# A change to a kernel

A Trainium2 kernel in raw Bass. Each change is traced through the code before it is run; then its result is given, and at the end why.

## The inputs

From the reference program:

~~~python
D_MODEL = 1024
BATCH = 1
SEQ = 512
DEPTH = 2
N_MIXERS = 2
CHUNK = 128
GMLP_WIDTH = D_MODEL
GMLP_GROUPS = 8
GMLP_GROUP_DIM = GMLP_WIDTH // GMLP_GROUPS
RWKV_HEAD = 64
RWKV_HEADS = D_MODEL // RWKV_HEAD
DECAY_LORA = 64
AAA_LORA = 64
MV_LORA = 32
GATE_LORA = 160
D_FF = 4 * D_MODEL
N_A = (DEPTH + 1) // 2
N_B = DEPTH // 2
N_VRES = max(N_B - 1, 0)
ALPHA = (2.0 * DEPTH) ** 0.25
BETA = (8.0 * DEPTH) ** -0.25
LN_EPS = 1e-5
GN_EPS = 64e-5
kernel_name = 'hybrid_gmlp_rwkv7_deepnorm_trunk'
~~~

The reference program's inputs, by name, type and shape:

~~~text
x: float32 [1, 512, 1024]
ln1_g: float32 [2, 1024]
ln1_b: float32 [2, 1024]
ln2_g: float32 [2, 1024]
ln2_b: float32 [2, 1024]
ffn_w1: float32 [2, 1024, 4096]
ffn_w2: float32 [2, 4096, 1024]
gm_w_in: float32 [1, 1024, 2048]
gm_vn_g: float32 [1, 1024]
gm_vn_b: float32 [1, 1024]
gm_ws: float32 [1, 8, 128, 128]
gm_bs: float32 [1, 8, 128]
gm_w_out: float32 [1, 1024, 1024]
rw_mu: float32 [1, 6, 1024]
rw_w_rkv: float32 [1, 3, 1024, 1024]
rw_w0: float32 [1, 1024]
rw_w1: float32 [1, 1024, 64]
rw_w2: float32 [1, 64, 1024]
rw_a0: float32 [1, 1024]
rw_a1: float32 [1, 1024, 64]
rw_a2: float32 [1, 64, 1024]
rw_g1: float32 [1, 1024, 160]
rw_g2: float32 [1, 160, 1024]
rw_k_k: float32 [1, 1024]
rw_k_a: float32 [1, 1024]
rw_r_k: float32 [1, 16, 64]
rw_gn_g: float32 [1, 1024]
rw_gn_b: float32 [1, 1024]
rw_w_o: float32 [1, 1024, 1024]
rw_v0: float32 [0, 1024]
rw_v1: float32 [0, 1024, 32]
rw_v2: float32 [0, 32, 1024]
~~~

## The kernel

This version passes the check below. Parts that the changes do not touch are left out, as marked.

~~~python
import math
from contextlib import ExitStack
import concourse.bass as bass
from concourse import mybir
P = 128
SLOTS = 4
LN_EPS = 1e-5
GN_EPS = 64e-5
BASE = 8
LEVELS = (8, 16, 32, 64)
ALU = mybir.AluOpType
ACT = mybir.ActivationFunctionType
# ... lines 13 to 30 left out
def trunk(nc, x, ln1_g, ln1_b, ln2_g, ln2_b, ffn_w1, ffn_w2, gm_w_in, gm_vn_g, gm_vn_b, gm_ws, gm_bs,
          gm_w_out, rw_mu, rw_w_rkv, rw_w0, rw_w1, rw_w2, rw_a0, rw_a1, rw_a2, rw_g1, rw_g2, rw_k_k,
          rw_k_a, rw_r_k, rw_gn_g, rw_gn_b, rw_w_o, out):
    _, S, D = x.shape
    depth, _, FF = ffn_w1.shape
    GROUPS = gm_ws.shape[1]
    TT, KT, FT = S // P, D // P, FF // P
    ALPHA = (2.0 * depth) ** 0.25
    HALF = D // 2
    HEADS, N = rw_r_k.shape[1:]
    LORA, GLORA = rw_w1.shape[2], rw_g1.shape[2]
# ... lines 42 to 45 left out
    assert (S, D, HALF) == (512, 1024, 512) and GROUPS == KT and HH * N == HALF
# ... lines 47 to 52 left out
    stream = [("v", "rows", KT, rows(gm_w_in[0], D)), ("u", "columns", KT, columns(gm_w_in[0][:, 0:D])),
              ("gm_out", "rows", KT, rows(gm_w_out[0])),
              ("up0", "columns", FT, columns(ffn_w1[0])), ("down0", "rows", FT, rows(ffn_w2[0])),
              ("key", "rows", KT, rows(rw_w_rkv[0, 1])), ("receptance", "rows", KT, rows(rw_w_rkv[0, 0])),
              ("value", "rows", KT, rows(rw_w_rkv[0, 2])), ("rw_out", "rows", KT, rows(rw_w_o[0])),
              ("up1", "columns", FT, columns(ffn_w1[1])), ("down1", "rows", FT, rows(ffn_w2[1]))]
# ... lines 59 to 61 left out
    first_slab, first_act, at, act_at = {}, {}, 0, 0
    for name, kind, count, _ in stream:
        first_slab[name] = at
        at += count
        if kind == "rows":
            first_act[name] = act_at
            act_at += count
    with ExitStack() as ctx:
# ... lines 70 to 85 left out
        a_hi = sb("a_hi", [P, SLOTS, S], F32R)
# ... lines 87 to 92 left out
        big = sb("big", [P, FT, S])
# ... lines 94 to 100 left out
        v_tok = sb("v_tok", [P, TT, D], at=place["big"])
        uT = sb("uT", [P, KT, S], at=place["big"] + 16384)
        gatedT = sb("gatedT", [P, KT, S], at=place["big"] + 32768)
        ws_in = sb("ws_in", [P, GROUPS, P], at=place["big"] + 49152)
        wsT = sb("wsT", [P, GROUPS, P], at=place["big"] + 53248)
        bs_all = sb("bs_all", [P, GROUPS, P], at=place["big"] + 57344)
# ... lines 107 to 114 left out
        cursor[:] = place["big"] + (FT * S - 4 * D) * 4, place["gains"]
        k_k, k_a, r_k = (over(name, [P, D]) for name in ("k_k", "k_a", "r_k"))
# ... lines 117 to 122 left out
        cursor[:] = place["xT_hi"], place["k_k"]
        lw1 = over("lw1", [P, KT, LORA])
        la1 = over("la1", [P, KT, LORA])
        lg1 = over("lg1", [P, KT, GLORA])
        lw2 = over("lw2", [LORA + 1, D])
        la2 = over("la2", [LORA + 1, D])
        lg2 = over("lg2", [P, D])
        lg2b = over("lg2b", [GLORA - P, D])
        assert cursor[0] <= place["big"]
        low_w = over("low_w", [LORA + 1, S])
        low_a = over("low_a", [LORA + 1, S])
        low_g = over("low_g", [P, S])
        low_gb = over("low_gb", [GLORA - P, S])
# ... lines 136 to 139 left out
        cursor[:] = place["xT_hi"], place["k_k"]
# ... lines 141 to 167 left out
        yT = sb("yT", [P, KT, S], at=place["big"])
        gn = sb("gn", [P, 2, D], at=place["gains"])
# ... lines 170 to 189 left out
        bank = [ctx.enter_context(nc.psum_tensor(f"bank{b}", [P, S], F32)) for b in range(8)]
        raw_in = [sem(f"raw_in{j}") for j in range(SLOTS)]
        w_hi_ready, w_lo_ready, slab_used = sem("w_hi_ready"), sem("w_lo_ready"), sem("slab_used")
        a_hi_ready, a_lo_ready = sem("a_hi_ready"), sem("a_lo_ready")
        tile_summed = sem("tile_summed")
        bank_read = sem("bank_read")
# ... lines 196 to 200 left out
        var_ready, std_ready, x_ready, v_ready = sem("var_ready"), sem("std_ready"), sem("x_ready"), sem("v_ready")
        mixed, gated = sem("mixed"), sem("gated")
        dve_done, pool_done = sem("dve_done"), sem("pool_done")
        stored = sem("stored")
        lora_in, rw_in, gn_in = sem("lora_in"), sem("rw_in"), sem("gn_in")
        lora_mixed, lora_used, lora_summed, low_ready = sem("lora_mixed"), sem("lora_used"), sem("lora_summed"), sem("low_ready")
# ... lines 207 to 230 left out
        def steps(engine, iteration):
            iteration(Step(0, 0), None, Step(0, 1))
            with engine.Fori(0, (STEPS - 2) // 2) as i:
# ... lines 234 to 238 left out
        def _(sp):
            sp.dma_start(x_tok[:], x[0].rearrange("(t p) n -> p t n", p=P)).then_inc(x_in, 16)
            def load(name, source, i, j):
                n0 = first_slab[name]
                if n0 + j >= SLOTS or not isinstance(i, int) or i > 0:
                    sp.wait_ge(w_lo_ready, i * SLOTS + (n0 + j - SLOTS + 1))
                dst = raw[:, j, :]
                if dict((s[0], s[1]) for s in stream)[name] == "columns":
                    dst = dst.rearrange("p (k c) -> p k c", c=P)
                sp.dma_start(dst, source(i * SLOTS + j)).then_inc(raw_in[j], 16)
            def load_early(t, half):
                sp.dma_start(early[:, half, :, :],
                             proj[0:4, t, :, half * HALF:(half + 1) * HALF].rearrange("u p n -> p u n")
                             ).then_inc(early_in[half], 16)
            def load_late(t, half):
                sp.dma_start(late[:, half, :, :],
                             proj[4:6, t, :, half * HALF:(half + 1) * HALF].rearrange("u p n -> p u n")
                             ).then_inc(late_in[half], 16)
            for name, _, count, source in stream:
                if count == KT:
                    for i in range(count // SLOTS):
                        for j in range(SLOTS):
                            if (name, i, j) == ("rw_out", 0, 1):
                                for z in range(2):
                                    sp.wait_ge(stage_out[z], 16 * 5 * TT // 2)
                                load_early(0, 0)
                                load_early(0, 1)
                                for z in range(2):
                                    sp.wait_ge(stage_out[z], 16 * 6 * TT // 2)
                                load_late(0, 0)
                                load_late(0, 1)
                                with sp.Fori(1, TT) as t:
                                    for half in range(2):
                                        sp.wait_ge(bonus_ready, t * 2 + (half - 1))
                                        load_early(t, half)
                                        sp.wait_ge(late_used, t * 2 + (half - 1))
# ... lines 275 to 282 stand in the diff
            sp.dma_start(out[0].rearrange("(t p) n -> p t n", p=P), x_tok[:]).then_inc(stored, 16)
            sp.wait_ge(stored, 16)
        @block.gpsimd
        def _(pool):
            nc.gpsimd.memset(ident[:], 0.0).then_inc(pool_done, 1)
            pool.wait_ge(pool_done, 1)
            nc.gpsimd.affine_select(out=ident[:], in_=ident[:], compare_op=ALU.not_equal, fill=1.0, base=0,
                                    pattern=[[-1, P]], channel_multiplier=1).then_inc(ident_ready, 1)
            pool.wait_ge(ws_arrived, 16)
            nc.gpsimd.affine_select(out=ws_in[:], in_=ws_in[:], compare_op=ALU.is_ge, fill=0.0, base=0,
                                    pattern=[[0, GROUPS], [-1, P]], channel_multiplier=1).then_inc(ws_masked, 1)
            def low_weights(i, j):
                pool.wait_ge(w_hi_ready, i * SLOTS + (j + 1))
                nc.gpsimd.tensor_tensor(w_lo[:, j, :], raw[:, j, :], w_hi[:, j, :].bitcast(F32),
                                        ALU.subtract).then_inc(w_lo_ready, 1)
            def low_groups(first, end):
                with pool.Fori(first, end) as i:
                    for j in range(SLOTS):
                        low_weights(i, j)
            low_groups(0, first_slab["key"] // SLOTS)
            pool.wait_ge(squared, FT + 2)
# ... lines 304 to 331 left out
            low_groups(first_slab["key"] // SLOTS, first_slab["rw_out"] // SLOTS)
            pool.wait_ge(gn_in, 32)
            pool.wait_ge(rw_in, 48)
# ... lines 335 to 346 left out
            def scale_k(n):
                now, gain = early[:, n.half], k_a[:, n.half * HALF:(n.half + 1) * HALF]
# ... lines 349 to 357 left out
            def bonus_terms(n):
# ... lines 359 to 364 left out
                nc.gpsimd.tensor_tensor(rk[:], rk[:], r_k[:, col], ALU.mult).then_inc(rk_ready, 1)
            def finish(s):
# ... lines 367 to 380 left out
                link(3, nc.gpsimd.tensor_tensor(yc[:], yc[:], gn[:, 0, col], ALU.mult))
                link(4, nc.gpsimd.tensor_tensor(yc[:], yc[:], gn[:, 1, col], ALU.add))
# ... lines 383 to 396 left out
            pool.wait_ge(a_lo_ready, first_act["value"] + KT)
            scale_k(Step(0, 0))
            pool.wait_ge(slab_used, first_slab["rw_out"])
# ... lines 400 to 402 left out
            low_groups(first_slab["rw_out"] // SLOTS, SLABS // SLOTS)
        @block.scalar
        def _(act):
            nc.scalar.dma_start(ws_in[:], gm_ws[0].rearrange("g t s -> t g s")).then_inc(ws_arrived, 16)
            nc.scalar.dma_start(mu_rows[:], rw_mu[0].rearrange("m (k p) -> (m k) p", p=P)).then_inc(mu_in, 16)
            nc.scalar.dma_start(bs_all[:], gm_bs.partition_broadcast(P).rearrange("p a g t -> p (a g) t")
                                ).then_inc(bs_arrived, 16)
            def load_gains(q, g, b):
                if q:
                    act.wait_ge(x_ready if q > 1 else v_ready, max(q - 1, 1) * TT)
                nc.scalar.dma_start(gains[:, 0, :], g.partition_broadcast(P).rearrange("p a n -> p (a n)")
                                    ).then_inc(gains_in, 16)
                nc.scalar.dma_start(gains[:, 1, :], b.partition_broadcast(P).rearrange("p a n -> p (a n)")
                                    ).then_inc(gains_in, 16)
            def round_weights(i, j, n0):
                n0, j = n0 + j // SLOTS * SLOTS, j % SLOTS
                act.wait_ge(raw_in[j], i * 16 + 16 * (n0 // SLOTS + 1))
                if not isinstance(i, int) or n0 + i * SLOTS >= SLOTS:
                    act.wait_ge(slab_used, i * SLOTS + (n0 + j - SLOTS + 1))
                nc.scalar.activation(w_hi[:, j, :], raw[:, j, :], ACT.Copy).then_inc(w_hi_ready, 1)
            AHEAD = 2
            def ahead(i, j, n0):
# ... lines 425 to 443 stand in the diff
                for j in range(AHEAD, SLOTS):
                    ahead(count // SLOTS - 1, j, first_slab[name])
            def turned(times, t, rounded=False):
                for h in range(2):
                    b = 2 * t + h
                    act.wait_ge(x_turned, times * 2 * TT + b + 1)
                    dst = (xT_hi[:, 4 * h:4 * h + 4, t * P:(t + 1) * P] if rounded
                           else xT[:, 4 * h:4 * h + 4, PAD + t * P:PAD + (t + 1) * P])
                    nc.scalar.activation(dst, bank[b][:].rearrange("p (k t) -> p k t", t=P), ACT.Copy
                                         ).then_inc(xT_ready, 1)
            def std_of(norm, t):
                act.wait_ge(var_ready, norm * TT + t + 1)
                nc.scalar.activation(std[:], mean_var[:, 1:2], ACT.Sqrt).then_inc(std_ready, 1)
            def finish_norm(name, count, norm, times, rounded=False):
                for t in range(TT):
                    if t == TT - 1:
                        next_weights(name, count)
# ... lines 461 to 464 left out
                if rounded:
                    for j in range(SLOTS - AHEAD, SLOTS):
                        round_weights(count // SLOTS, j, first_slab[name])
# ... lines 468 to 475 left out
            for h in range(2):
                act.wait_ge(wsT_summed, h + 1)
                nc.scalar.activation(wsT[:, 4 * h:4 * h + 4, :], bank[6 + h][:].rearrange("p (g t) -> p g t", t=P),
                                     ACT.Copy).then_inc(wsT_ready, 1)
            act.wait_ge(mu_turned, 1)
            nc.scalar.activation(mu[:].rearrange("p m k -> p (m k)"), bank[5][:, 0:6 * KT], ACT.Copy
                                 ).then_inc(mu_ready, 1)
            act.wait_ge(xT_ready, 2 * TT)
            row_product("v", KT, lambda k: xT[:, k, PAD:])
            for t in range(TT):
                if t < TT - 1:
                    act.wait_ge(tile_summed, t + 1)
                else:
                    next_weights("v", KT)
                    act.wait_ge(slab_used, first_slab["u"])
                for h in range(2):
                    nc.scalar.activation(v_tok[:, t, h * HALF:(h + 1) * HALF], bank[2 * t + h][:], ACT.Gelu
                                         ).then_inc(v_read, 1)
            for f in range(KT):
                n0 = first_slab["u"]
                ahead(f // SLOTS, f % SLOTS, n0)
                if f in (1, 2, 3, 4):
                    std_of(0, f - 1)
                act.wait_ge(slab_used, n0 + f + 1)
                nc.scalar.activation(uT[:, f, :], bank[f % SLOTS][:], ACT.Gelu).then_inc(bank_read, 1)
# ... lines 501 to 515 stand in the diff
                    if layer or not (isinstance(i, int) and i == 0 and j < 2):
                        act.wait_ge(squared, i * SLOTS + (FT * layer + j + 1))
                    nc.scalar.activation(relu[:, j % 2, :], bank[j][:], ACT.Relu).then_inc(bank_read, 1)
                    if further:
                        round_weights(i, j + SLOTS, n0)
                with act.Fori(0, FT // SLOTS - 1) as i:
                    for j in range(SLOTS):
# ... lines 523 to 547 stand in the diff
                    act.wait_ge(stage_out[z % 2], 16 * (z // 2))
                for h in range(2):
                    nc.scalar.activation(stage[:, z % 2, h * HALF:(h + 1) * HALF], bank[2 * t + h][:], function
                                         ).then_inc(proj_read, 1)
                act.wait_ge(proj_read, 2 * z + 2)
                nc.scalar.dma_start(proj[(SIG, AA, 4 + GG, KK, RR, 4 + VV)[u], t], stage[:, z % 2, :]).then_inc(stage_out[z % 2], 16)
            def square_kk(n):
                act.wait_ge(kk_scaled, n.nth(1, 1))
                nc.scalar.activation(scratch[:], kkn[:], ACT.Square).then_inc(kk_squared, 1)
            def norm_of(n):
                act.wait_ge(ss_ready, n.nth(1, 1))
                nc.scalar.activation(small[:, NORM, :], small[:, SQ, :], ACT.Sqrt).then_inc(norm_ready, 1)
            products = ("key", "receptance", "value")
            def left_operand(u, k):
                act.wait_ge(x_mixed, u * KT + k + 1)
                nc.scalar.activation(a_hi[:, k % SLOTS, :], mix[:, k % SLOTS, :], ACT.Copy).then_inc(a_hi_ready, 1)
            for u, function in enumerate((ACT.Sigmoid, ACT.Sigmoid, ACT.Copy)):
                for t in range(TT):
# ... lines 566 to 569 left out
            for u, name in enumerate(products):
                n0 = first_slab[name]
# ... lines 572 to 579 left out
                for t in range(TT):
                    if t < TT - 1:
                        act.wait_ge(tile_summed, row_products.index(name) * (TT - 1) + t + 1)
                    else:
# ... lines 584 to 586 left out
                        act.wait_ge(slab_used, n0 + KT)
                    projected(3 + u, t, ACT.Copy)
# ... lines 589 to 595 left out
            def copy_x(s):
                act.wait_ge(x_summed, s.nth(1, 1))
                nc.scalar.activation(xs[:], bank[4][:], ACT.Copy).then_inc(xs_ready, 1)
            def copy_u(s):
                act.wait_ge(u_summed, s.nth(1, 1))
                nc.scalar.activation(us[:], bank[5][:], ACT.Copy).then_inc(us_ready, 1)
# ... lines 602 to 607 left out
            def iteration(q, s, n):
                for p in range(PAIRS):
                    act.wait_ge(turned_summed, q.nth(PAIRS, p + 1))
                    nc.scalar.activation(turned4[:, q.half, p].rearrange("p a t -> p (a t)"), bank[4 + p][:],
                                         ACT.Copy).then_inc(turned_ready, 1)
                for z in range(STAGES):
                    if z in ON_ACT:
                        for g in range(2):
                            act.wait_ge(inv_summed, q.nth(2 * STAGES, 2 * z + g + 1))
                            nc.scalar.activation(inverse[q.half][z][3][:, 4 * g:4 * g + 4, :],
                                                 bank[2 * (z % 2) + g][:].rearrange("p (h t) -> p h t", t=P), ACT.Copy
# ... lines 619 to 633 left out
            for z in range(2):
                act.wait_ge(stage_out[z], 16 * 6 * TT // 2)
            steps(act, iteration)
            last_step = Step(0, STEPS - 1)
            copy_x(last_step)
            copy_u(last_step)
            square_y(last_step)
            std_y(last_step)
            act.wait_ge(late_used, STEPS)
            next_weights("value", KT)
            load_gains(3, ln1_g[1:2], ln1_b[1:2])
            for t in range(TT):
                for h in range(2):
                    act.wait_ge(y_turned, 2 * t + h + 1)
                    nc.scalar.activation(yT[:, 4 * h:4 * h + 4, t * P:(t + 1) * P],
                                         bank[2 * t + h][:].rearrange("p (k t) -> p k t", t=P), ACT.Copy
                                         ).then_inc(yT_ready, 1)
            act.wait_ge(yT_ready, 2 * TT)
# ... lines 652 to 658 stand in the diff
            done = Tally(dve_done)
            def then(instruction):
                dve.wait_ge(dve_done, done.inc(instruction))
            then(nc.vector.memset(xT[:, :, 0:PAD], 0.0))
            then(nc.vector.memset(relu[:], 0.0))
            nc.vector.memset(stats[:, 0, :], 0.0).then_inc(squared, 1)
            nc.vector.memset(stats[:, 1, :], 0.0).then_inc(squared, 1)
            def low_of(i, j, m0, source):
                dve.wait_ge(a_hi_ready, i * SLOTS + (m0 + j + 1))
                nc.vector.tensor_tensor(a_lo[:, j, :], source(i * SLOTS + j), a_hi[:, j, :].bitcast(F32),
                                        ALU.subtract).then_inc(a_lo_ready, 1)
            def groups(count, body):
                if count == KT:
                    for i in range(count // SLOTS):
                        for j in range(SLOTS):
                            body(i, j)
                else:
                    with dve.Fori(0, count // SLOTS) as i:
                        for j in range(SLOTS):
                            body(i, j)
# ... lines 679 to 691 left out
            def residual_norm(name, which, times, split=True):
                dve.wait_ge(gains_in, 32 * (which + 2))
                product = [s[0] for s in stream if s[1] == "rows"].index(name)
                for t in range(TT):
                    if t < TT - 1:
                        dve.wait_ge(tile_summed, product * (TT - 1) + t + 1)
                    else:
                        dve.wait_ge(slab_used, first_slab[name] + dict((s[0], s[2]) for s in stream)[name])
# ... lines 700 to 704 left out
                    normalise(x_tok[:, t, :], (which + 1) * TT + t, x_ready)
# ... lines 706 to 715 left out
                    nc.vector.tensor_tensor(xT_lo[:, k, t * P:(t + 1) * P],
                                            bank[2 * t + h][:].rearrange("p (k t) -> p k t", t=P),
                                            xT_hi[:, k, t * P:(t + 1) * P].bitcast(F32), ALU.subtract
                                            ).then_inc(xT_split, 1)
            def split_x(t, times):
                dve.wait_ge(xT_ready, times * 2 * TT + 2 * (t + 1))
                here = slice(t * P, (t + 1) * P)
                src = xT[:, :, PAD + t * P:PAD + (t + 1) * P]
                then(nc.vector.tensor_copy(xT_hi[:, :, here], src))
                for h in range(2):
                    k = slice(4 * h, 4 * h + 4)
                    nc.vector.tensor_tensor(xT_lo[:, k, here], src[:, k, :], xT_hi[:, k, here].bitcast(F32),
                                            ALU.subtract).then_inc(xT_split, 1)
            for t in range(TT):
                split_x(t, 0)
            groups(KT, lambda i, j: low_of(i, j, first_act["v"], lambda k: xT[:, k, PAD:]))
            dve.wait_ge(gains_in, 32)
            for t in range(TT):
# ... lines 734 to 739 stand in the diff
                dve.wait_ge(bank_read, g + 1)
                nc.vector.tensor_tensor(chunk, bank[4 + g % 4][:].rearrange("p (c t) -> p c t", t=P),
                                        bs_all[:, g:g + 1, :].broadcast_to([P, TT, P]), ALU.add
                                        ).then_inc(gated, 1)
# ... lines 744 to 758 stand in the diff
            nc.vector.memset(low_a[LORA:LORA + 1, :], 1.0).then_inc(ones_ready, 1)
            dve.wait_ge(mu_ready, 1)
            dve.wait_ge(xT_ready, 3 * 2 * TT)
            R_MIX, W_MIX, K_MIX, V_MIX, A_MIX, G_MIX = range(6)
            def mix_into(dst, k, m):
                return nc.vector.scalar_tensor_tensor(dst, xxT[:, k, :], mu[:, m, k:k + 1], xT[:, k, PAD:],
                                                      ALU.mult, ALU.add)
            for k in range(KT):
                then(nc.vector.tensor_tensor(xxT[:, k, :], xT[:, k, PAD - 1:PAD - 1 + S], xT[:, k, PAD:],
                                             ALU.subtract))
                if k >= 2:
                    dve.wait_ge(lora_used, k - 1)
                for m, which in enumerate((W_MIX, A_MIX, G_MIX)):
                    mix_into(lora_mix[:, k % 2, m, :], k, which).then_inc(lora_mixed, 1)
            for u, (name, which) in enumerate((("key", K_MIX), ("receptance", R_MIX), ("value", V_MIX))):
                m0 = first_act[name]
                def mix_slab(k):
                    if u * KT + k >= SLOTS:
# ... lines 777 to 780 left out
                for k in range(KT):
                    low_of(k // SLOTS, k % SLOTS, m0, lambda k: mix[:, k % SLOTS, :])
                    if k + 2 < KT:
                        mix_slab(k + 2)
            dve.wait_ge(rw_in, 48)
# ... lines 786 to 796 left out
            def scale_kk(n):
                dve.wait_ge(early_in[n.half], n.loaded())
                nc.vector.tensor_tensor(kkn[:], early[:, n.half, KK, :], k_k[:, n.half * HALF:(n.half + 1) * HALF],
# ... lines 800 to 941 left out
            dve.wait_ge(slab_used, first_slab["rw_out"])
# ... lines 943 to 957 left out
            variance_y(last_step)
            rstd_y(last_step)
            groups(KT, lambda i, j: low_of(i, j, first_act["rw_out"], lambda k: yT[:, k, :]))
            residual_norm("rw_out", 2, 3)
            mlp(1, KT + FT)
            residual_norm("down1", 3, None)
        @block.tensor
        def _(pe):
            def slab_arrived(n):
                pe.wait_ge(w_hi_ready, n + 1)
                pe.wait_ge(w_lo_ready, n + 1)
            def row_tile(j, t, start, stop):
                tok = slice(t * P, (t + 1) * P)
                for a, ws in ((a_hi, (w_hi, w_lo)), (a_lo, (w_hi,))):
                    for w in ws:
                        for h in range(2):
                            last = nc.tensor.matmul(bank[2 * t + h][:], a[:, j, tok], w[:, j, h * HALF:(h + 1) * HALF],
# ... lines 975 to 981 stand in the diff
                    pe.wait_ge(w_lo_ready, i * SLOTS + (n0 + j + 1))
                    pe.wait_ge(a_hi_ready, i * SLOTS + (m0 + j + 1))
                    pe.wait_ge(a_lo_ready, i * SLOTS + (m0 + j + 1))
# ... lines 985 to 991 stand in the diff
                        last.then_inc(slab_used, 1)
                group(0, True)
                if count > 2 * SLOTS:
                    with pe.Fori(1, count // SLOTS - 1) as i:
                        group(i, False)
                for t in range(TT):
                    for j in range(SLOTS):
                        if t == 0:
                            arrived(count // SLOTS - 1, j)
                        last = row_tile(j, t, False, j == SLOTS - 1)
                        if t == TT - 1:
                            last.then_inc(slab_used, 1)
                            if turning is not None and j == 1:
                                turn_x(turning, 1)
                    if t < TT - 1:
                        last.then_inc(tile_summed, 1)
                    if turning is not None and t == 2:
                        turn_x(turning, 0)
                if turning is not None and not split_turns:
                    for t in range(2, TT):
                        turn_x(turning, t)
            def column_slab(i, j, n0, tokens=slice(0, S), used=True):
                pe.wait_ge(w_hi_ready, i * SLOTS + (n0 + j + 1))
                pe.wait_ge(w_lo_ready, i * SLOTS + (n0 + j + 1))
                for k in range(KT):
                    col = slice(k * P, (k + 1) * P)
                    dst = bank[j][:, tokens]
                    nc.tensor.matmul(dst, w_hi[:, j, col], xT_hi[:, k, tokens], start=k == 0, stop=False)
                    nc.tensor.matmul(dst, w_hi[:, j, col], xT_lo[:, k, tokens], start=False, stop=False)
                    last = nc.tensor.matmul(dst, w_lo[:, j, col], xT_hi[:, k, tokens], start=False,
                                            stop=k == KT - 1)
                if used:
                    last.then_inc(slab_used, 1)
            def turn_x(norms, t):
                if norms is not None:
                    pe.wait_ge(x_ready, norms * TT + t + 1)
                for h in range(2):
                    for k in range(4):
                        last = nc.tensor.transpose(bank[2 * t + h][:, k * P:(k + 1) * P],
                                                   x_tok[:, t, (4 * h + k) * P:(4 * h + k + 1) * P], ident[:])
                    last.then_inc(x_turned, 1)
            pe.wait_ge(x_in, 16)
            pe.wait_ge(ident_ready, 1)
            for t in range(TT):
                turn_x(None, t)
            pe.wait_ge(ws_masked, 1)
            for h in range(2):
                pe.wait_ge(xT_ready, 7 + h)
                for g in range(4):
                    last = nc.tensor.transpose(bank[6 + h][:, g * P:(g + 1) * P], ws_in[:, 4 * h + g, :], ident[:])
                last.then_inc(wsT_summed, 1)
            pe.wait_ge(xT_ready, 2 * TT)
            pe.wait_ge(mu_in, 16)
            nc.tensor.transpose(bank[5][:, 0:6 * KT], mu_rows[:], ident[0:6 * KT, 0:6 * KT]).then_inc(mu_turned, 1)
            pe.wait_ge(wsT_ready, 2)
# ... lines 1047 to 1069 stand in the diff
                for f in range(SLOTS):
                    column_slab(0, f, n0, slice(0, 2 * P), False)
                    if f >= 2:
                        turn_x(norms, f)
                pe.wait_ge(xT_split, splits + 2 * TT)
                for f in range(SLOTS):
                    column_slab(0, f, n0, slice(2 * P, S))
                with pe.Fori(1, FT // SLOTS) as i:
# ... lines 1078 to 1091 stand in the diff
                                                start=k == 0, stop=k == KT - 1)
                if k < KT - 1:
                    last.then_inc(lora_used, 1)
# ... lines 1095 to 1103 stand in the diff
                        for n, (a, w) in enumerate(terms):
                            last = nc.tensor.matmul(bank[2 * t + h][:], a[:, t * P:(t + 1) * P],
                                                    w[:, h * HALF:(h + 1) * HALF], start=n == 0,
                                                    stop=n == len(terms) - 1)
                    last.then_inc(bank_projected, 1)
            for u, name in enumerate(("key", "receptance", "value")):
                row_product(name, KT, None, lambda t: pe.wait_ge(proj_read, 8 * (u + 2) + 2 * t + 2))
            pe.wait_ge(masks_ready, 1)
            def head(ap, h):
                return ap[:, h * N:(h + 1) * N]
            def log_decays(n):
                sig = early[:, n.half, SIG, :]
                pe.wait_ge(early_in[n.half], n.loaded())
                nc.tensor.matmul(bank[4][:], cumulate[:], sig, start=True, stop=True)
                for p in range(PAIRS):
                    last = nc.tensor.matmul(bank[5][:, 2 * p:2 * p + 2], sig[:, p * P:(p + 1) * P],
                                            halves[:], start=True, stop=True)
                last.then_inc(cum_summed, 1)
            def interactions(q):
                pe.wait_ge(exp_ready, q.nth(4, 4))
                pe.wait_ge(tok_ready, q.nth(4, 4))
                for p in range(PAIRS):
                    c = slice(p * P, (p + 1) * P)
                    for a, source in enumerate((tok_ar[:, A_, c], tok_ar[:, R_, c],
                                                tok_bk[:, q.half, 0, c], tok_bk[:, q.half, 1, c])):
                        last = nc.tensor.transpose(bank[4 + p][:, a * P:(a + 1) * P], source, ident[:])
                    last.then_inc(turned_summed, 1)
                for p in range(PAIRS):
                    pe.wait_ge(turned_ready, q.nth(PAIRS, p + 1))
                    for e in range(2):
# ... lines 1134 to 1138 left out
                        for g, left in enumerate((B_, K_)):
# ... lines 1140 to 1187 left out
            def iteration(q, s, n):
                interactions(q)
                for z, (what, left, right, _, _, next_to_last) in enumerate(inverse[q.half]):
                    for g in range(2):
# ... lines 1192 to 1203 left out
                        for h in range(4 * g, 4 * g + 4):
                            dst = bank[2 * (z % 2) + g][:, (h % 4) * P:(h % 4 + 1) * P]
                            if what == "turn":
                                last = nc.tensor.transpose(dst, left[:, h, :], ident[:])
                            else:
                                last = nc.tensor.matmul(dst, left[:, h, :], right[:, h, :], start=True, stop=True)
                        last.then_inc(inv_summed, 1)
                    if z > 0:
                        continue
# ... lines 1213 to 1241 left out
            row_product("rw_out", KT, 2, split_turns=True)
            mlp(1, 2, 4 * TT, KT + FT, None)
_INS = ["x", "ln1_g", "ln1_b", "ln2_g", "ln2_b", "ffn_w1", "ffn_w2", "gm_w_in", "gm_vn_g", "gm_vn_b", "gm_ws",
        "gm_bs", "gm_w_out", "rw_mu", "rw_w_rkv", "rw_w0", "rw_w1", "rw_w2", "rw_a0", "rw_a1", "rw_a2", "rw_g1",
        "rw_g2", "rw_k_k", "rw_k_a", "rw_r_k", "rw_gn_g", "rw_gn_b", "rw_w_o"]
# ... lines 1247 to 1260 left out
~~~

## The check

Each version is built for the chip and then run in the instruction-level simulator with its race detector on. The run must end, and the outputs must be finite and agree with the reference within bounds. A version can fail by a data race, a semaphore race, a deadlock, NaN or inf, wrong values, a read of memory that it has not written, or a refusal by the build. The simulator fills memory that was never written with NaN and refuses most reads of bytes that still belong to an earlier tile.

## Change 1, to the kernel above

~~~diff
--- before.py
+++ after.py
@@ -275,8 +275,29 @@
                                         load_late(t, half)
                                 sp.wait_ge(late_used, STEPS)
                             load(name, source, i, j)
+                        if (name, i) == ("key", 0):
+                            sp.wait_ge(slab_used, first_slab["key"])
+                            for row, vector in ((k_k, rw_k_k), (k_a, rw_k_a),
+                                                (r_k, rw_r_k.rearrange("a h n -> a (h n)"))):
+                                sp.dma_start(row[:], vector.partition_broadcast(P).rearrange("p a n -> p (a n)")
+                                             ).then_inc(rw_in, 16)
+                            sp.wait_ge(x_ready, 2 * TT)
+                            for g, vector in enumerate((rw_gn_g, rw_gn_b)):
+                                sp.dma_start(gn[:, g, :], vector.partition_broadcast(P).rearrange("p a n -> p (a n)")
+                                             ).then_inc(gn_in, 16)
                 else:
-                    with sp.Fori(0, count // SLOTS) as i:
+                    for j in range(SLOTS):
+                        load(name, source, 0, j)
+                    if name == "down0":
+                        sp.wait_ge(slab_used, first_slab["down0"])
+                        for dst, small_source in ((lw1[:], rw_w1[0].rearrange("(k p) n -> p k n", p=P)),
+                                                  (la1[:], rw_a1[0].rearrange("(k p) n -> p k n", p=P)),
+                                                  (lg1[:], rw_g1[0].rearrange("(k p) n -> p k n", p=P)),
+                                                  (lw2[0:LORA, :], rw_w2[0]), (lw2[LORA:LORA + 1, :], rw_w0),
+                                                  (la2[0:LORA, :], rw_a2[0]), (la2[LORA:LORA + 1, :], rw_a0),
+                                                  (lg2[:], rw_g2[0, 0:P]), (lg2b[:], rw_g2[0, P:GLORA])):
+                            sp.dma_start(dst, small_source).then_inc(lora_in, 16)
+                    with sp.Fori(1, count // SLOTS) as i:
                         for j in range(SLOTS):
                             load(name, source, i, j)
             sp.wait_ge(x_ready, 4 * TT)
@@ -425,19 +446,22 @@
                 if isinstance(i, int) and n0 + i * SLOTS + j + AHEAD >= SLABS:
                     return
                 round_weights(i, j + AHEAD, n0)
-            def row_product(name, count, source, wait_source=None):
+            def row_product(name, count, source, wait_source=None, begun=0):
                 n0 = first_slab[name]
                 def group(i, aheads):
                     for j in range(SLOTS):
                         if j < aheads:
                             ahead(i, j, n0)
+                        if isinstance(i, int) and i * SLOTS + j < begun:
+                            continue
                         if wait_source is not None:
                             wait_source(i * SLOTS + j)
                         nc.scalar.activation(a_hi[:, j, :], source(i * SLOTS + j), ACT.Copy).then_inc(a_hi_ready, 1)
                 if count == KT:
                     group(0, SLOTS)
                 else:
-                    with act.Fori(0, count // SLOTS - 1) as i:
+                    group(0, SLOTS)
+                    with act.Fori(1, count // SLOTS - 1) as i:
                         group(i, SLOTS)
                 group(count // SLOTS - 1, AHEAD)
             def next_weights(name, count):
@@ -501,15 +525,7 @@
             load_gains(1, ln1_g[0:1], ln1_b[0:1])
             row_product("gm_out", KT, lambda k: gatedT[:, k, :], lambda k: act.wait_ge(gated, 2 * k + 2))
             finish_norm("gm_out", KT, 1, 1, True)
-            def load_small():
-                for dst, source in ((lw1[:], rw_w1[0].rearrange("(k p) n -> p k n", p=P)),
-                                    (la1[:], rw_a1[0].rearrange("(k p) n -> p k n", p=P)),
-                                    (lg1[:], rw_g1[0].rearrange("(k p) n -> p k n", p=P)),
-                                    (lw2[0:LORA, :], rw_w2[0]), (lw2[LORA:LORA + 1, :], rw_w0),
-                                    (la2[0:LORA, :], rw_a2[0]), (la2[LORA:LORA + 1, :], rw_a0),
-                                    (lg2[:], rw_g2[0, 0:P]), (lg2b[:], rw_g2[0, P:GLORA])):
-                    nc.scalar.dma_start(dst, source).then_inc(lora_in, 16)
-            def mlp(layer, up_before, loads_between=False):
+            def mlp(layer):
                 n0 = first_slab[f"up{layer}"]
                 def up_body(i, j, further=True):
                     act.wait_ge(slab_used, i * SLOTS + (n0 + j + 1))
@@ -523,25 +539,18 @@
                         up_body(i, j)
                 for j in range(SLOTS):
                     up_body(FT // SLOTS - 1, j, j < AHEAD)
+                    if j < 2:
+                        nc.scalar.activation(a_hi[:, j, :], big[:, j, :], ACT.Copy).then_inc(a_hi_ready, 1)
                 act.wait_ge(squared, FT * (layer + 1) + 2)
-                if loads_between:
-                    load_small()
-                row_product(f"down{layer}", FT, lambda k: big[:, k, :])
+                row_product(f"down{layer}", FT, lambda k: big[:, k, :], begun=2)
             load_gains(2, ln2_g[0:1], ln2_b[0:1])
-            mlp(0, KT, loads_between=True)
+            mlp(0)
             finish_norm("down0", FT, 2, 2)
-            for row, source in ((k_k, rw_k_k), (k_a, rw_k_a), (r_k, rw_r_k.rearrange("a h n -> a (h n)"))):
-                nc.scalar.dma_start(row[:], source.partition_broadcast(P).rearrange("p a n -> p (a n)")
-                                    ).then_inc(rw_in, 16)
-            act.wait_ge(x_ready, 2 * TT)
-            for g, source in enumerate((rw_gn_g, rw_gn_b)):
-                nc.scalar.dma_start(gn[:, g, :], source.partition_broadcast(P).rearrange("p a n -> p (a n)")
-                                    ).then_inc(gn_in, 16)
             act.wait_ge(lora_summed, 1)
-            nc.scalar.activation(low_w[0:LORA, :], bank[0][0:LORA, :], ACT.Tanh).then_inc(low_ready, 1)
-            nc.scalar.activation(low_a[0:LORA, :], bank[1][0:LORA, :], ACT.Copy).then_inc(low_ready, 1)
-            nc.scalar.activation(low_g[:], bank[2][:], ACT.Sigmoid).then_inc(low_ready, 1)
-            nc.scalar.activation(low_gb[:], bank[3][0:GLORA - P, :], ACT.Sigmoid).then_inc(low_ready, 1)
+            nc.scalar.activation(low_w[0:LORA, :], bank[4][0:LORA, :], ACT.Tanh).then_inc(low_ready, 1)
+            nc.scalar.activation(low_a[0:LORA, :], bank[5][0:LORA, :], ACT.Copy).then_inc(low_ready, 1)
+            nc.scalar.activation(low_g[:], bank[6][:], ACT.Sigmoid).then_inc(low_ready, 1)
+            nc.scalar.activation(low_gb[:], bank[7][0:GLORA - P, :], ACT.Sigmoid).then_inc(low_ready, 1)
             def projected(u, t, function, weights=None):
                 z = u * TT + t
                 if z >= 2:
@@ -652,7 +661,7 @@
             row_product("rw_out", KT, lambda k: yT[:, k, :])
             finish_norm("rw_out", KT, 3, 3, True)
             load_gains(4, ln2_g[1:2], ln2_b[1:2])
-            mlp(1, KT + FT)
+            mlp(1)
             finish_norm("down1", FT, 4, None)
         @block.vector
         def _(dve):
@@ -734,6 +743,8 @@
                 dve.wait_ge(v_read, 2 * t + 2)
                 normalise(v_tok[:, t, :], t, v_ready)
             dve.wait_ge(bs_arrived, 16)
+            def low_gated(k):
+                low_of(k // SLOTS, k % SLOTS, first_act["gm_out"], lambda k: gatedT[:, k, :])
             for g in range(GROUPS):
                 dve.wait_ge(mixed, g + 1)
                 chunk = gatedT[:, g, :].rearrange("p (c t) -> p c t", t=P)
@@ -744,15 +755,31 @@
                 dve.wait_ge(gated, 2 * g + 1)
                 nc.vector.tensor_tensor(gatedT[:, g, :], gatedT[:, g, :], uT[:, g, :], ALU.mult
                                         ).then_inc(gated, 1)
-            groups(KT, lambda i, j: low_of(i, j, first_act["gm_out"], lambda k: gatedT[:, k, :]))
+                if g in (GROUPS - 3, GROUPS - 2):
+                    low_gated(g - (GROUPS - 3))
+            for k in range(2, KT):
+                low_gated(k)
             residual_norm("gm_out", 0, 1)
             def mlp(layer, up_before):
                 def square(i, j):
                     dve.wait_ge(bank_read, i * SLOTS + (up_before + j + 1))
                     nc.vector.tensor_tensor(big[:, i * SLOTS + j, :], relu[:, j % 2, :], relu[:, j % 2, :],
                                             ALU.mult).then_inc(squared, 1)
-                groups(FT, square)
-                groups(FT, lambda i, j: low_of(i, j, first_act[f"down{layer}"], lambda k: big[:, k, :]))
+                def low(i, j):
+                    low_of(i, j, first_act[f"down{layer}"], lambda k: big[:, k, :])
+                last = FT // SLOTS - 1
+                with dve.Fori(0, last) as i:
+                    for j in range(SLOTS):
+                        square(i, j)
+                for j in range(SLOTS):
+                    square(last, j)
+                    if j < 2:
+                        low(0, j)
+                for j in range(2, SLOTS):
+                    low(0, j)
+                with dve.Fori(1, last + 1) as i:
+                    for j in range(SLOTS):
+                        low(i, j)
             mlp(0, KT)
             residual_norm("down0", 1, 2, False)
             then(nc.vector.memset(low_w[LORA:LORA + 1, :], 1.0))
@@ -975,7 +1002,8 @@
                                                     start=start and a is a_hi and w is w_hi,
                                                     stop=stop and a is a_lo)
                 return last
-            def row_product(name, count, turning=None, bank_free=None, split_turns=False):
+            def row_product(name, count, turning=None, bank_free=None, split_turns=False,
+                            first_tiles=range(TT)):
                 n0, m0 = first_slab[name], first_act[name]
                 def arrived(i, j):
                     pe.wait_ge(w_hi_ready, i * SLOTS + (n0 + j + 1))
@@ -985,7 +1013,7 @@
                 def group(i, start):
                     for j in range(SLOTS):
                         arrived(i, j)
-                        for t in range(TT):
+                        for t in first_tiles if start and j == 0 else range(TT):
                             if start and j == 0 and bank_free is not None:
                                 bank_free(t)
                             last = row_tile(j, t, start and j == 0, False)
@@ -1047,23 +1075,25 @@
             pe.wait_ge(mu_ready, 1)
             row_product("v", KT)
             pe.wait_ge(xT_split, 2 * TT)
+            def mix_tokens(g):
+                pe.wait_ge(v_ready, TT)
+                if g >= 4:
+                    pe.wait_ge(gated, 2 * (g - 4) + 1)
+                for c in range(TT):
+                    last = nc.tensor.matmul(bank[4 + g % 4][:, c * P:(c + 1) * P], v_tok[:, c, g * P:(g + 1) * P],
+                                            wsT[:, g, :], start=True, stop=True)
+                last.then_inc(mixed, 1)
             for f in range(KT):
                 if f < 4:
                     pe.wait_ge(v_read, f + 1)
                 else:
                     pe.wait_ge(bank_read, f - 3)
                 column_slab(f // SLOTS, f % SLOTS, first_slab["u"])
-            pe.wait_ge(v_ready, TT)
-            for g in range(GROUPS):
-                if g >= 4:
-                    pe.wait_ge(gated, 2 * (g - 4) + 1)
-                for c in range(TT):
-                    last = nc.tensor.matmul(bank[4 + g % 4][:, c * P:(c + 1) * P], v_tok[:, c, g * P:(g + 1) * P],
-                                            wsT[:, g, :], start=True, stop=True)
-                last.then_inc(mixed, 1)
-            pe.wait_ge(bank_read, KT)
-            pe.wait_ge(gated, 2 * GROUPS)
-            row_product("gm_out", KT, 0, split_turns=True)
+                if f >= KT // 2:
+                    for g in (2 * f - KT, 2 * f - KT + 1):
+                        mix_tokens(g)
+            row_product("gm_out", KT, 0, split_turns=True, bank_free=lambda t: (
+                pe.wait_ge(bank_read, KT - 2 + 2 * t) if t < 2 else pe.wait_ge(gated, 2 * (KT - 6 + 2 * t - 1) + 1)))
             def mlp(layer, norms, splits, up_before, turning):
                 n0 = first_slab[f"up{layer}"]
                 pe.wait_ge(xT_split, splits + TT)
@@ -1078,14 +1108,14 @@
                     for j in range(SLOTS):
                         pe.wait_ge(bank_read, i * SLOTS + (up_before + j - SLOTS + 1))
                         column_slab(i, j, n0)
-                pe.wait_ge(bank_read, up_before + FT)
-                row_product(f"down{layer}", FT, turning)
+                row_product(f"down{layer}", FT, turning, first_tiles=(2, 3, 0, 1),
+                            bank_free=lambda t: pe.wait_ge(bank_read, up_before + FT - (2 - 2 * t if t < 2 else 4)))
             mlp(0, 0, 2 * TT, KT, 1)
             pe.wait_ge(xT_ready, 3 * 2 * TT)
             pe.wait_ge(lora_in, 16 * 9)
             for k in range(KT):
-                for m, products in enumerate((((0, lw1[:, k, :]),), ((1, la1[:, k, :]),),
-                                              ((2, lg1[:, k, 0:P]), (3, lg1[:, k, P:GLORA])))):
+                for m, products in enumerate((((4, lw1[:, k, :]),), ((5, la1[:, k, :]),),
+                                              ((6, lg1[:, k, 0:P]), (7, lg1[:, k, P:GLORA])))):
                     pe.wait_ge(lora_mixed, 3 * k + m + 1)
                     for b, w in products:
                         last = nc.tensor.matmul(bank[b][0:w.shape[1], :], w, lora_mix[:, k % 2, m, :],
@@ -1095,9 +1125,11 @@
                 else:
                     last.then_inc(lora_summed, 1)
             pe.wait_ge(ones_ready, 1)
-            pe.wait_ge(low_ready, 4)
+            pe.wait_ge(low_ready, 1)
             for u, terms in enumerate((((low_w, lw2),), ((low_a, la2),), ((low_g, lg2), (low_gb, lg2b)))):
                 for t in range(TT):
+                    if (u, t) == (0, 2):
+                        pe.wait_ge(low_ready, 4)
                     for h in range(2):
                         if u:
                             pe.wait_ge(proj_read, 8 * (u - 1) + 2 * t + h + 1)
~~~

### Trace

1. Hunks in order.
   - SP: after key slabs 0..3, `k_k, k_a, r_k` (rw_in) and `gn` (gn_in) load here. For the up and down streams, trip 0 is unrolled. After down0's first four slabs the nine LoRA loads go out (lora_in).
   - ACT `row_product`: `begun`, trip 0 unrolled. ACT mlp: `a_hi` slots 0 and 1 filled in the last up group. Small loads removed; LoRA results read from banks 4..7.
   - DVE: gm_out lows 0 and 1 moved into the gating loop; down lows 0 and 1 moved between the last squares.
   - PE: `first_tiles`, `bank_free`. Mixing interleaved with the second half of u. gm_out and down waits split by tile. LoRA banks 4..7, `low_ready` split.

2. Slab bases: v 0, u 8, gm_out 16, up0 24, down0 56, key 88. Act bases: v 0, gm_out 8, down0 16.

3. SP small loads. Can they overwrite live xT_hi or xT_lo? `sp.wait_ge(slab_used, first_slab["down0"])` is 56, met when up0's last matmul completes. The skill's tensor engine page says matmuls complete in program order, so all reads of both are done. The DVE reads of xT_hi that produce xT_lo precede `xT_split`, which PE waited on. Size: 2048+2048+5120+4*4096 = 25600 bytes. xT_hi and xT_lo would take 32768. The lines placing them (87 to 92) are left out, but the kept assert ends the range before `big`. The old wait was `squared`, and among the buffers still read between the two waits are relu and big. Big is excluded by the assert; where relu lies is not printed.

4. Can SP stall the chain at 56? It has loaded down0 0..3. Up0's end needs only up0 slabs, and ACT's `round_weights` in that stretch rounds down0 0 and 1. Slab 4 is needed only after PE passes 56. Trips: `load(..., 0, j)`, then Fori(1, 8) gives 1..7, 32 loads. PE waits `lora_in` 144 = 9 DMAs, the full count.

5. SP key loads. `k_k` begins at big+49152 and the three rows end at 61440, inside old squares 24..29. `slab_used` 88 says PE consumed all of down0, hence ACT and DVE reads of big ended. `gn` overlays gains, and `x_ready` 8 is the same guard as in the removed ACT code. Does x_ready 8 need key slab 4 or later, still unloaded? `next_weights("down0")` rounds key 0 and 1, both loaded; `finish_norm` for down0 has rounded=False. Some of its lines are left out. Consumers wait rw_in 48 and gn_in 32, full totals.

6. Removed ACT wait x_ready 8: the next ACT work waits `lora_summed`, which follows `lora_mixed` from DVE after residual_norm. That chain is stronger.

7. ACT early `a_hi`. At layer 0, `up_body(7, 0)` waits squared >= 28+0+1 = 29; less two memsets this is 27 squares, so big[0] exists. At j=1 it is 30, so big[1] exists. Layer 1: 61 and 62, the same after 34 earlier. Is slot 0 still read by gm_out's matmuls? `act.wait_ge(slab_used, 28 + (24+0+1))` = 53 exceeds 24, so no. Then `begun=2` skips k=0 and 1 and keeps both `ahead` calls; k=2 and 3 come after squared 34. Static 0, Fori 1..6, static 7: 30 copies plus two, 32 a_hi_ready.

8. DVE down: squares 0..27, square 28, low 0, square 29, low 1, squares 30 and 31, low 2 and 3, Fori 1..7. low 0 waits a_hi_ready 17, sent by ACT after the bank_read that square 28 already needed. In between, ACT's `round_weights` needs slab_used 53 and raw down0 0, both available. ACT's j=2 waits squared 31, which is square 28 done, so no cycle. The same-engine read of big[0] after its DVE write is ordered through squared to a_hi_ready. The old `a_lo` slot is covered by ACT's slab_used wait.

9. PE down. Up's last slabs 28..31 sit in banks 0..3. Tiles 2 and 3 wait bank_read up_before+28, tile 0 waits +30 (banks 0 and 1 read), tile 1 waits +32. Banks 4..7 held x transposes; ACT's read into xT_hi and DVE's xT_lo read both precede the `xT_split` wait. Is `start` applied to every bank despite the new order? All four tiles are visited once at j=0 with start true. `last.then_inc(slab_used, 1)` stands after the t loop on whichever matmul is last, and in-order completion covers the rest.

10. u and mixing. PE: slab f=4 (bank_read 1), then g=0 and 1 wait v_ready 4. That needs `std_of(0, 3)`, which ACT issues at f=4 before waiting for slab_used 13. Its `ahead` there rounds u slab 6 and needs slab_used 11. No cycle. f=5: g=2,3. f=6: g=4 waits gated 1, g=5 waits 3. f=7: g=6 waits 5, g=7 waits 7. DVE for g=0..3 needs mixed g+1 and bank_read up to 4; satisfied. Columns use banks 0..3 and mixing 4..7; v's tiles in 4..7 were read before v_ready.

11. DVE gating. At g=5 low 0 needs a_hi_ready 9. ACT must finish f=7, which needs PE slab 7; PE's mix 4 and 5 before it need only gated 3. Then `ahead(0,0,16)` rounds slab 18 and needs slab_used 15; gated 2 is met. At g=6 low 1 needs 10: `ahead(0,1)` needs slab_used 16, u complete. At k=2 ACT needs 17, the first gm_out slab, whose tile 3 waits for gated 15. Would DVE be stuck behind k=2? It is not: only k=0 and 1 are in the loop, so g=7 goes on; mixed 8 comes from PE before gm_out.

12. gm_out bank_free: t=0 bank_read 6 (f=4,5 in banks 0,1); t=1 bank_read 8; t=2 gated 2*5+1 = 11, g=5's add has read bank 5; t=3 gated 15, g=7's add has read bank 7. The multiply reads only gatedT and uT. The dropped gated 16 is regained through a_hi for k=7.

13. LoRA banks. PE waits xT_ready 24, so ACT has copied banks 0..7. Matmuls fill 4..7. Projection u=0 with t=0,1 writes banks 0..3 and reads low_w and lw2: low_ready 1 and ones_ready cover them. Before t=2, banks 4 and 5, comes low_ready 4, so ACT has read 4..7. low_a, low_g are first read at u=1.

14. Weighing. No printed line leaves an access unordered, no wait exceeds its increments, and operands keep legal forms. The riskiest new access is gm_out tile 3 writing banks 6 and 7 while gating still runs; the lambda's gated 15 closes it, and the two-slot limit on early lows avoids the cycle. The residual risk is the unseen layout behind the earlier LoRA loads. The forecast is a pass.

Verdict before the run: it passes the check (chance of passing: 88 in 100).

### Result

The version passed the check.

## Why change 1 passed

A near version deadlocked:

~~~text
DeadlockException: Deadlock detected!
simulate(): machine quiescent with 33 timeline(s) still parked — deadlock:
  core 0 I-1107: parked on SemWait { wait: SyncWait { sync_type: semaphore, id: 106, ant_name: Some("slab_used"), wait_mode: sem_ge_imm, wait_value: Some(17), wait_reg: None }, receive_overhead_ns: 8 }
  core 0 I-183: parked on SemWait { wait: SyncWait { sync_type: semaphore, id: 105, ant_name: Some("w_lo_ready"), wait_mode: sem_ge_imm, wait_value: Some(21), wait_reg: None }, receive_overhead_ns: 0 }
[cut]
~~~

From that version to this one:

~~~diff
--- before.py
+++ after.py
@@ -756,7 +756,7 @@
                 nc.vector.tensor_tensor(gatedT[:, g, :], gatedT[:, g, :], uT[:, g, :], ALU.mult
                                         ).then_inc(gated, 1)
-                if 2 <= g < 2 + SLOTS - 1:
-                    low_gated(g - 2)
-            for k in range(SLOTS - 1, KT):
+                if g in (GROUPS - 3, GROUPS - 2):
+                    low_gated(g - (GROUPS - 3))
+            for k in range(2, KT):
                 low_gated(k)
             residual_norm("gm_out", 0, 1)
~~~

The riskiest place is the early `low_gated` calls inside the gating loop, set against PE's split waits for gm_out.

In the near version, g=4 also calls `low_gated(2)`, which waits for a_hi_ready 8+2+1 = 11. Before that copy, ACT runs `ahead(0, 2, 16)`. It rounds slab 20 and waits for slab_used 17, the value in the message; I-1107 is likely this ACT wait. Count 17 is the first gm_out slab. Its tiles 2 and 3 wait for gated 11 and 15, but DVE is parked with gated at 10. The cycle is DVE, ACT, PE, DVE. The w_lo_ready 21 wait is likely SP's load of slab 24, a consequence.

Here `if g in (GROUPS - 3, GROUPS - 2)` admits only slots 0 and 1. Their `ahead` calls need slab_used 15 and 16, both from u slabs. PE reaches u's last slab needing no more than gated 3 from the mixes before it. `for k in range(2, KT)` starts after gated 16, so PE can finish slab 16 and ACT can pass 17.

The deciding rule comes from the code: DVE must not wait for a gm_out slab's completion before it has issued gated 15. The message supports it.

The trace in hindsight. The forecast was right. Step 11 decided it: it found "At k=2 ACT needs 17, the first gm_out slab, whose tile 3 waits for gated 15", the near version's cycle, and step 14 named the two-slot limit that avoids it. Step 13 is false in "low_a, low_g are first read at u=1": only low_a is; low_g and low_gb are first read at u=2, both after low_ready 4. The other recounted values match the code. Step 3 on the placement of relu and xT, and step 5 on finish_norm's unseen part, rested on left-out lines. The pass settles those doubts for the simulator only; a chip run is not run.

To carry over. When an engine's later work is hoisted into a loop that still feeds another engine, trace each hoisted wait through the weight prefetch issued before its producer. Find the first index whose prefetch needs a slab that cannot finish until that loop does.
